# A change to a kernel

A Trainium2 kernel in Tile for eight cores. Each change is traced through the code before it is run; then its result is given, and at the end why.

## The reference

~~~python
import jax, jax.numpy as jnp
from jax import lax
import numpy as np
D_MODEL = 1024
BATCH = 1
SEQ = 512
DEPTH = 2
ATT_HEAD_DIM = 64
ATT_DIM = D_MODEL // 2
ATT_HEADS = ATT_DIM // ATT_HEAD_DIM
Q_BLOCK = 128
CONV_DIM = D_MODEL // 2
CONV_WIDTH = 3
POOL_WINDOWS = (2, 4, 8, 16)
N_POOL_GROUPS = len(POOL_WINDOWS)
POOL_DIM = D_MODEL // 2
POOL_GROUP_DIM = POOL_DIM // N_POOL_GROUPS
N_BRANCHES = 3
BRANCH_DIM = D_MODEL // 2
IN_COLS = 3 * ATT_DIM + 3 * CONV_DIM + POOL_DIM + N_BRANCHES * D_MODEL
PEER_HEADS = 8
N_KEYS = 128
N_EXPERTS = N_KEYS * N_KEYS
PEER_QUERY_DIM = 256
PEER_HALF_DIM = PEER_QUERY_DIM // 2
PEER_TOPK = 16
PEER_TOKEN_CHUNK = 128
PLE_DIM = 256
RMS_EPS = 1e-6
kernel_name = "hybrid_stickbreak_conv_pool_peer"
def rmsnorm(x, g):
    xf = x.astype(jnp.float32)
    y = xf * lax.rsqrt(jnp.mean(xf * xf, axis=-1, keepdims=True) + RMS_EPS)
    return (y * g.astype(jnp.float32)).astype(x.dtype)
def stick_breaking_attention(q, k, v):
    b, h, s, dh = q.shape
    nb = s // Q_BLOCK
    scale = dh ** -0.5
    q_blocks = q.reshape(b, h, nb, Q_BLOCK, dh).transpose(2, 0, 1, 3, 4)
    k_pos = jnp.arange(s)
    def block(args):
        blk, q_blk = args
        q_pos = blk * Q_BLOCK + jnp.arange(Q_BLOCK)
        mask = k_pos[None, :] < q_pos[:, None]
        z = jnp.einsum('bhqd,bhkd->bhqk', q_blk, k).astype(jnp.float32) * scale
        log_beta = jax.nn.log_sigmoid(z)
        log_stay = jnp.where(mask, jax.nn.log_sigmoid(-z), 0.0)
        log_remain = lax.cumsum(log_stay, axis=3, reverse=True) - log_stay
        w = jnp.where(mask, jnp.exp(log_beta + log_remain), 0.0)
        return jnp.einsum('bhqk,bhkd->bhqd', w.astype(v.dtype), v)
    out = lax.map(block, (jnp.arange(nb), q_blocks))
    return out.transpose(1, 2, 0, 3, 4).reshape(b, h, s, dh)
def causal_short_conv(u, w):
    s = u.shape[1]
    up = jnp.pad(u, ((0, 0), (CONV_WIDTH - 1, 0), (0, 0)))
    return sum(w[j] * up[:, j:j + s] for j in range(CONV_WIDTH))
def causal_pool_mixer(u, pool_w):
    s = u.shape[1]
    pos = jnp.arange(s)
    outs = []
    for gi, win in enumerate(POOL_WINDOWS):
        ug = u[..., gi * POOL_GROUP_DIM:(gi + 1) * POOL_GROUP_DIM].astype(jnp.float32)
        cs = jnp.cumsum(ug, axis=1)
        shifted = jnp.pad(cs, ((0, 0), (win, 0), (0, 0)))[:, :s]
        count = jnp.minimum(pos + 1, win).astype(jnp.float32)
        pooled = (cs - shifted) / count[None, :, None] - ug
        outs.append(jnp.einsum('bsc,cd->bsd', pooled.astype(u.dtype), pool_w[gi]))
    return jnp.concatenate(outs, axis=-1)
def peer_ffn(xn, w_query, sub_keys, expert_u, expert_v):
    b, s, d = xn.shape
    q = jnp.einsum('bsd,dn->bsn', xn, w_query).reshape(b, s, PEER_HEADS, 2, PEER_HALF_DIM)
    scores = jnp.einsum('bshpc,hpkc->bshpk', q, sub_keys).astype(jnp.float32)
    half_vals, half_idx = lax.top_k(scores, PEER_TOPK)
    cand_vals = (half_vals[..., 0, :, None] + half_vals[..., 1, None, :]).reshape(
        b, s, PEER_HEADS, PEER_TOPK * PEER_TOPK)
    cand_idx = (half_idx[..., 0, :, None] * N_KEYS + half_idx[..., 1, None, :]).reshape(
        b, s, PEER_HEADS, PEER_TOPK * PEER_TOPK)
    top_vals, top_pos = lax.top_k(cand_vals, PEER_TOPK)
    expert_idx = jnp.take_along_axis(cand_idx, top_pos, axis=-1)
    gates = jax.nn.softmax(top_vals, axis=-1)
    n_chunks = (b * s) // PEER_TOKEN_CHUNK
    n_sel = PEER_HEADS * PEER_TOPK
    xc = xn.reshape(n_chunks, PEER_TOKEN_CHUNK, d)
    ic = expert_idx.reshape(n_chunks, PEER_TOKEN_CHUNK, n_sel)
    gc = gates.reshape(n_chunks, PEER_TOKEN_CHUNK, n_sel).astype(xn.dtype)
    def chunk(args):
        x_t, i_t, g_t = args
        u = jnp.take(expert_u, i_t, axis=0)
        act = jax.nn.gelu(jnp.einsum('ted,td->te', u, x_t)) * g_t
        return jnp.einsum('te,ted->td', act, jnp.take(expert_v, i_t, axis=0))
    return lax.map(chunk, (xc, ic, gc)).reshape(b, s, d)
def setup_float32(seed: int = 0) -> dict:
    key = jax.random.key(0)
    ks = jax.random.split(key, 20)
    def nrm(k, shape, scale):
        return jax.random.normal(k, shape, jnp.float32) * scale
    return {
        "x": nrm(ks[0], (BATCH, SEQ, D_MODEL), 1.0),
        "p": nrm(ks[1], (DEPTH, BATCH, SEQ, PLE_DIM), 1.0),
        "norm_mix": 1.0 + nrm(ks[2], (DEPTH, D_MODEL), 0.02),
        "w_in": nrm(ks[3], (DEPTH, D_MODEL, IN_COLS), D_MODEL ** -0.5),
        "q_norm": 1.0 + nrm(ks[4], (DEPTH, ATT_HEAD_DIM), 0.02),
        "k_norm": 1.0 + nrm(ks[5], (DEPTH, ATT_HEAD_DIM), 0.02),
        "conv_w": nrm(ks[6], (DEPTH, CONV_WIDTH, CONV_DIM), CONV_WIDTH ** -0.5),
        "pool_w": nrm(ks[7], (DEPTH, N_POOL_GROUPS, POOL_GROUP_DIM, POOL_GROUP_DIM), POOL_GROUP_DIM ** -0.5),
        "pool_scale": 1.0 + nrm(ks[8], (DEPTH, POOL_DIM), 0.02),
        "w_branch": nrm(ks[9], (DEPTH, N_BRANCHES, BRANCH_DIM, D_MODEL), BRANCH_DIM ** -0.5),
        "w_out": nrm(ks[10], (DEPTH, D_MODEL, D_MODEL), D_MODEL ** -0.5),
        "norm_ffn": 1.0 + nrm(ks[11], (DEPTH, D_MODEL), 0.02),
        "w_query": nrm(ks[12], (DEPTH, D_MODEL, PEER_HEADS * PEER_QUERY_DIM), D_MODEL ** -0.5),
        "sub_keys": nrm(ks[13], (DEPTH, PEER_HEADS, 2, N_KEYS, PEER_HALF_DIM), PEER_HALF_DIM ** -0.5),
        "expert_u": nrm(ks[14], (DEPTH, N_EXPERTS, D_MODEL), D_MODEL ** -0.5),
        "expert_v": nrm(ks[15], (DEPTH, N_EXPERTS, D_MODEL), PEER_HEADS ** -0.5),
        "norm_ple": 1.0 + nrm(ks[16], (DEPTH, D_MODEL), 0.02),
        "w_ple_gate": nrm(ks[17], (DEPTH, D_MODEL, D_MODEL), D_MODEL ** -0.5),
        "w_ple_proj": nrm(ks[18], (DEPTH, PLE_DIM, D_MODEL), PLE_DIM ** -0.5),
    }
def reference_float32(x, p, norm_mix, w_in, q_norm, k_norm, conv_w, pool_w, pool_scale, w_branch,
              w_out, norm_ffn, w_query, sub_keys, expert_u, expert_v, norm_ple,
              w_ple_gate, w_ple_proj):
    b, s, _ = x.shape
    splits = np.cumsum([ATT_DIM, ATT_DIM, ATT_DIM, CONV_DIM, CONV_DIM, CONV_DIM, POOL_DIM])
    h = x
    for i in range(DEPTH):
        xn = rmsnorm(h, norm_mix[i])
        proj = jnp.einsum('bsd,dn->bsn', xn, w_in[i])
        q, k, v, cb, cc, cu, pu, gate_logits = jnp.split(proj, splits, axis=-1)
        def heads(t):
            return t.reshape(b, s, ATT_HEADS, ATT_HEAD_DIM).transpose(0, 2, 1, 3)
        qh = rmsnorm(heads(q), q_norm[i])
        kh = rmsnorm(heads(k), k_norm[i])
        att = stick_breaking_attention(qh, kh, heads(v))
        att = att.transpose(0, 2, 1, 3).reshape(b, s, ATT_DIM)
        conv = cb * causal_short_conv(cc * cu, conv_w[i])
        pool = causal_pool_mixer(pu, pool_w[i]) * pool_scale[i]
        branches = jnp.stack([att, conv, pool], axis=2)
        branch_d = jnp.einsum('bsjc,jcd->bsjd', branches, w_branch[i])
        gates = jax.nn.sigmoid(gate_logits.reshape(b, s, N_BRANCHES, D_MODEL))
        mixed = jnp.sum(gates * branch_d, axis=2)
        h = h + jnp.einsum('bsd,de->bse', mixed, w_out[i])
        h = h + peer_ffn(rmsnorm(h, norm_ffn[i]), w_query[i], sub_keys[i], expert_u[i], expert_v[i])
        ple_gate = jax.nn.sigmoid(jnp.einsum('bsd,de->bse', rmsnorm(h, norm_ple[i]), w_ple_gate[i]))
        h = h + ple_gate * jnp.einsum('bsr,rd->bsd', p[i], w_ple_proj[i])
    return h
_drawn_inputs = setup_float32
def setup_float32(seed=0):
    import zlib
    import numpy as np
    out = dict(_drawn_inputs(seed))
    spreads = {}
    factors = {'q_norm': 4.365, 'k_norm': 4.07, 'pool_scale': 2.696, 'norm_ple': 32.829}
    for name, (base, spread) in spreads.items():
        noise = np.random.default_rng([zlib.crc32(name.encode()), seed]).standard_normal(out[name].shape)
        drawn = base * np.exp(spread * noise) if base else spread * noise
        out[name] = __import__('jax').numpy.asarray(drawn.astype(out[name].dtype))
    for name, factor in factors.items():
        out[name] = (out[name] * factor).astype(out[name].dtype)
    return out
def setup_inputs():
    return {k: jnp.asarray(v).astype(jnp.bfloat16) for k, v in setup_float32(0).items()}
def reference(**inputs):
    out = reference_float32(**{k: v.astype(jnp.float32) for k, v in inputs.items()})
    return jax.tree.map(lambda v: v.astype(jnp.bfloat16), out)
~~~

## The kernel

This version passes the check below. Parts that the changes do not touch are left out, as marked.

~~~python
import numpy as np
import ml_dtypes
import concourse.bass as bass
import concourse.tile as tile
from concourse import mybir
F32 = mybir.dt.float32
BF = mybir.dt.bfloat16
F16 = mybir.dt.float16
I32 = mybir.dt.int32
ACT = mybir.ActivationFunctionType
ALU = mybir.AluOpType
GROUP = [list(range(8))]
CORES = ("core_a", "core_b", "hbm")
EPS = 1e-6
KEY_SCALE = 8000.0
KEY_TOP = 129500.0
KEY_FLOOR = 1500.0
def input_shard_spec():
    return {
        "conv_w": (None, None, CORES),
        "pool_w": (None, ("core_a", "core_b"), None, "hbm"),
        "pool_scale": (None, CORES),
        "expert_u": (None, CORES, None),
        "expert_v": (None, CORES, None),
        "w_branch": (None, None, None, CORES),
        "sub_keys": (None, CORES, None, None, None),
        "w_query": (None, None, CORES),
    }
# ... lines 29 to 52 left out
def kernel(tc: tile.TileContext, ins: dict, outs: list) -> None:
    nc = tc.nc
    V, A, G, PE, SP = nc.vector, nc.scalar, nc.gpsimd, nc.tensor, nc.sync
# ... lines 56 to 62 left out
    with tc.sbuf_pool(name="w", bufs=1) as W, tc.psum_pool(name="ps", bufs=1) as P:
        def psum(shape, u, dt=F32):
            return P.tile(shape, dt, name=f"c{u}", tag=f"c{u}", bufs=2)
        def psum_big(shape, dt=F32):
            return P.tile(shape, dt, name="hv", tag="hv", bufs=2)
        def psum_fill(shape, dt=F32):
            return P.tile(shape, dt, name="fl", tag="fl", bufs=2)
        def tmp(shape, dt, name, bufs=1):
            return W.tile(shape, dt, name=name, tag=name, bufs=bufs)
        x4 = []
        for t in range(4):
            x = W.tile([128, 1024], BF, name=f"x{t}", tag=f"ut{12 + t}")
            SP.dma_start(out=x[:], in_=ins["x"][0, t * 128 : t * 128 + 128, :])
            x4.append(x)
        cbf = W.tile([128, 256], BF, name="cbf")
        A.dma_start(out=cbf[:], in_=d_bf[:, :])
        identb, mean = cbf[:, 0:128], cbf[:, 128:256]
        cf = W.tile([128, f16c.shape[1]], F16, name="cf")
        A.dma_start(out=cf[:], in_=d_f16[:, :])
        sm = W.tile([58, 128], BF, name="sm")
        G.memset(sm[:], 0.0)
        for i, k in enumerate(("norm_mix", "norm_ffn", "norm_ple")):
            G.dma_start(out=sm[i * 16 : i * 16 + 16, :], in_=ins[k][:, :].rearrange("l (m p) -> (l m) p", p=128))
        G.dma_start(out=sm[48:50, 0:64], in_=ins["q_norm"][:, :])
        G.dma_start(out=sm[48:50, 64:128], in_=ins["k_norm"][:, :])
        G.dma_start(out=sm[50:56, 0:64], in_=ins["conv_w"][:, :, :].rearrange("l j c -> (l j) c"))
        G.dma_start(out=sm[56:58, 0:64], in_=ins["pool_scale"][:, :])
        C = {k: cf[:, a : a + n] for k, (a, n) in off.items()}
        iota = C["iota"].rearrange("p (i t) -> p i t", t=8)
        epst = W.tile([128, 3], F32, name="epst")
        V.memset(epst[:, 0:1], EPS)
        V.memset(epst[:, 1:2], -0.5 * KEY_TOP / KEY_SCALE)
        V.memset(epst[:, 2:3], 1.0)
        smp = psum_fill([128, 58], BF)
        PE.transpose(smp[:], sm[:], identb[0:58, 0:58])
        smt = W.tile([128, 58], F32, name="smt")
        V.tensor_copy(smt[:], smp[:])
        V.tensor_scalar(smt[0:64, 48:50], smt[0:64, 48:50], 0.125, None, ALU.mult)
        def newton(x, n):
            a = tmp([128, n], F32, f"na{n}", 2)
            r = tmp([128, n], F32, f"nr{n}", 2)
            V.tensor_scalar(r[:].bitcast(I32), x[:].bitcast(I32), -0.5, float(0x5F3759DF), ALU.mult, ALU.add)
            for _ in range(2):
                V.scalar_tensor_tensor(a[:], x[:], -0.5, r[:], ALU.mult, ALU.mult)
                V.tensor_tensor(a[:], a[:], r[:], ALU.mult)
                V.scalar_tensor_tensor(r[:], a[:], 1.5, r[:], ALU.add, ALU.mult)
            return r
        def first_norm(u):
            ss = tmp([128, 2], F32, "ss", 2)
            for t in range(2):
                sq = W.tile([128, 1024], BF, name="xsq", tag=f"ut{8 + u * 2 + t}")
                xt = x4[u * 2 + t]
                if t:
                    V.scalar_tensor_tensor(sq[:], xt[:], 1.0, xt[:], ALU.mult, ALU.mult, accum_out=ss[:, t : t + 1])
                else:
                    A.activation(sq[:], xt[:], ACT.Square, accum_out=ss[:, t : t + 1])
            x = tmp([128, 2], F32, "rx2", 2)
            V.tensor_scalar(x[:], ss[:], 1.0 / 1024.0, EPS, ALU.mult, ALU.add)
            r = newton(x, 2)
            X = W.tile([128, 8, 8, 32], F16, name=f"X{u}", tag=f"X{u}")
            for t in range(2):
                xn = W.tile([128, 1024], F16, name="xnat", tag=f"ut{4 + u * 2 + t}")
                V.tensor_scalar(xn[:], x4[u * 2 + t][:], r[:, t : t + 1], None, ALU.mult)
                pt = psum_big([128, 8, 128], F16)
                for m in range(8):
                    PE.transpose(pt[:, m, :], xn[:, m * 128 : m * 128 + 128], C["ident"])
                V.tensor_tensor(
                    X[:, t * 4 : t * 4 + 4, :, :].rearrange("p r m j -> p m r j"),
                    pt[:].rearrange("p m (r j) -> p m r j", r=4),
                    smt[:, 0:8].unsqueeze(2).unsqueeze(3).to_broadcast([128, 8, 4, 32]),
                    ALU.mult,
                )
            return X
        def load_own():
            w["xs"] = []
            for u in range(2):
                xs = W.tile([32, 1024], BF, name=f"xs{u}", tag="ex", bufs=2)
                SP.dma_start(out=xs[:], in_=ins["x"][0, bass.ds(pid * 32 + u * 256, 32), :])
                w["xs"].append(xs)
        def own_tokens():
            h = []
            for u in range(2):
                xs = w["xs"][u]
                pst = psum_big([128, 8, 32], BF)
                for m in range(8):
                    PE.transpose(pst[:, m, :], xs[:, m * 128 : m * 128 + 128], identb[0:32, 0:32])
                t = W.tile([128, 8, 32], F32, name=f"h{u}")
                V.tensor_copy(t[:], pst[:])
                h.append(t)
            return h
        def rms(which, l, u):
            o = which * 16 + l * 8
            sq = tmp([128, 8, 32], BF, "sq", 2)
            A.activation(sq[:], h[u][:], ACT.Square)
            hg = tmp([128, 8, 32], F32, "hg", 2)
            G.tensor_tensor(hg[:], h[u][:], smt[:, o : o + 8].unsqueeze(2).to_broadcast([128, 8, 32]), ALU.mult)
            ms = psum([128, 32], u)
            for m in range(8):
                PE.matmul(ms[:], lhsT=mean, rhs=sq[:, m, :], start=(m == 0), stop=(m == 7))
            x = tmp([128, 32], F32, "rx", 2)
            V.tensor_scalar(x[:], ms[:], EPS, None, ALU.add)
            r = newton(x, 32)
            xn = tmp([128, 8, 32], F16, "xn", 2)
            V.tensor_tensor(xn[:], hg[:], r[:].unsqueeze(1).to_broadcast([128, 8, 32]), ALU.mult)
            return xn
        def exchange(dst, src, u, **pattern):
            with tc.collective(
                replica_groups=GROUP, shared_outs=[dst[0]], sems=1, stream=f"u{u}"
            ) as cc:
                n = cc.remote_dma_broadcast_einops(dst[1], src, remote_sem=cc.sems[0], **pattern)
                cc.wait_inc(cc.sems[0], n or 16, acquire=[dst[0]])
        def allgather(xn, u):
            X = W.tile([128, 8, 8, 32], F16, name=f"X{u}", tag=f"X{u}")
            exchange((X[:], X[:]), xn[:], u, repeat="R p m t -> S p R m t")
            return X
        def v3(ap):
            return ap.rearrange("p (r j) -> p r j", r=8)
        def pace(first, behind):
            tc.add_manual_dep(
                first.ins, behind.ins.name, mybir.DependencyInfo(mybir.DependencyClass.Sync, mybir.DependencyReason.DATA),
                reason="pace",
            )
        def load_in(l, behind=None):
            w = {}
            w["win"] = win = W.tile([128, 8, 7, 128], BF, name="win", tag="win")
            wv = ins["w_in"][l, :, :].rearrange("(m p) n -> p m n", p=128)
            for i in (0, 1, 2, 3, 4, 5):
                t, o = ((0, 0), (0, 64), (1, 0), (1, 64), (2, 0), (2, 64))[i]
                d = SP.dma_start(out=win[:, :, t, o : o + 64], in_=wv[:, :, bass.ds(pid * 64 + i * 512, 64)])
                if behind:
                    pace(d, behind)
            SP.dma_start(out=win[:, :, 3, :], in_=wv[:, :, bass.ds((pid >> 1) * 128 + 3072, 128)])
            for b in range(3):
                SP.dma_start(out=win[:, :, 4 + b, :], in_=wv[:, :, bass.ds(pid * 128 + 3584 + b * 1024, 128)])
            w["pw"] = pw = W.tile([128, 64], BF, name="pw", tag="pw")
            SP.dma_start(out=pw[:], in_=ins["pool_w"][l, 0, :, :])
            return w
        def load_branch(l, w, rs):
            if "wb" not in w:
                w["wb"] = W.tile([128, 3, 4, 128], BF, name="wb", tag="wb")
            for r in rs:
                for b in range(3):
                    SP.dma_start(
                        out=w["wb"][r * 16 : r * 16 + 16, b, :, :],
                        in_=ins["w_branch"][l, b, r * 64 : r * 64 + 64, :].rearrange("(k p) d -> p k d", p=16),
                    )
        def load_query(l, w):
            w["wq"] = wq = W.tile([128, 8, 256], BF, name="wq", tag="wq")
            SP.dma_start(out=wq[:], in_=ins["w_query"][l, :, :].rearrange("(k p) n -> p k n", p=128))
            w["skn"] = skn = W.tile([128, 2, 128], BF, name="skn", tag="skn")
            SP.dma_start(out=skn[:], in_=ins["sub_keys"][l, 0, :, :, :].rearrange("t k c -> k t c"))
        def load_embed(l, w):
            for u in range(2):
                w[f"pn{u}"] = pn = W.tile([32, 256], BF, name=f"pn{u}", tag=f"pn{u}")
                SP.dma_start(out=pn[:], in_=ins["p"][l, 0, bass.ds(pid * 32 + u * 256, 32), :])
            w["wpp"] = wpp = W.tile([128, 2, 1024], BF, name="wpp", tag="wpp")
            SP.dma_start(out=wpp[:], in_=ins["w_ple_proj"][l, :, :].rearrange("(k p) n -> p k n", p=128))
        def load_wo(l, w):
            w["wo"] = wo = W.tile([128, 8, 1024], BF, name="wo", tag="wo")
            for k in range(0, 8, 4):
                SP.dma_start(
                    out=wo[:, k : k + 4, :],
                    in_=ins["w_out"][l, k * 128 : k * 128 + 512, :].rearrange("(k p) n -> p k n", p=128),
                )
        def mixer(l, u, w, st):
            win = w["win"]
            X = allgather(rms(0, l, u), u) if l else first_norm(u)
            yield
            def proj(ps, t):
                for m in range(8):
                    st["mm"] = PE.matmul(v3(ps), lhsT=win[:, m, t, :], rhs=X[:, :, m, :], start=(m == 0), stop=(m == 7))
            pqk = psum([128, 2, 256], u)
            proj(pqk[:, 0, :], 0)
            st["gate"] = st["mm"]
            sqk = tmp([128, 256], F16, "sqk")
            act = A.activation(sqk[:], pqk[:, 0, :], ACT.Square)
            with tc.issue_after(act.ins):
                act = A.preload_act_table_set("natural_log_exp_and_others")
            PE.matmul(pqk[:, 1, :], lhsT=C["blk"], rhs=sqk[:], start=True, stop=True)
            rk = tmp([128, 256], F32, "rk")
            with tc.issue_after(act.ins):
                A.activation(rk[:], pqk[:, 1, :], ACT.Ln, bias=epst[:, 0:1])
            A.activation(rk[:], rk[:], ACT.Exp, scale=-0.5)
            qT = tmp([64, 256], F16, "qT")
            kT = tmp([64, 256], F16, f"kT{u}")
            V.scalar_tensor_tensor(qT[:], pqk[0:64, 0, :], smt[0:64, 48 + l : 49 + l], rk[0:64, :], ALU.mult, ALU.mult)
            V.scalar_tensor_tensor(
                kT[:], pqk[64:128, 0, :], smt[64:128, 48 + l : 49 + l], rk[64:128, :], ALU.mult, ALU.mult
            )
            pvc = psum([128, 256], u)
            proj(pvc[:], 1)
            vT = tmp([64, 256], F16, "vT")
            A.copy(vT[:], pvc[0:64, :])
            cb = tmp([64, 256], F32, "cb")
            A.copy(cb[:], pvc[64:128, :])
            pv = psum([128, 2, 64], u, F16)
            for t in range(2):
# ... lines 260 to 262 left out
            st[f"kT{u}"], st[f"vn{u}"] = kT, vn
            BRs = tmp([64, 3, 256], F16, "BRs", 2)
            mask2 = C["mask"].unsqueeze(1).to_broadcast([128, 2, 128])
            def diag(ap):
                return ap[:, 0:384].rearrange("p (b q) -> p b q", b=3)[:, 0:3:2, :]
            banks = []
            for kind in ("tri", "low")[: u + 1]:
# ... lines 270 to 277 left out
                e = W.tile([128, 512], F32, name="e", tag="tm", bufs=3)
                A.activation(e[:, 0:n], z[:, 0:n], ACT.Abs)
                A.activation(e[:, 0:n], e[:, 0:n], ACT.Exp, scale=-1.0)
                A.activation(e[:, 0:n], e[:, 0:n], ACT.Ln, bias=epst[:, 2:3])
                sf = tmp([128, 512], F32, "sf", 2)
                V.scalar_tensor_tensor(sf[:, 0:n], z[:, 0:n], 0.0, e[:, 0:n], ALU.max, ALU.add)
                s16 = tmp([128, 512], F16, "s16", 2)
                if kind == "tri":
                    V.tensor_tensor(diag(s16), diag(sf), mask2, ALU.mult)
                    A.copy(s16[:, 128:256], sf[:, 128:256])
                else:
                    V.tensor_copy(s16[:], sf[:])
                banks.append((kind, n, z, sf, s16))
            po = psum([128, 256], u)
            first = True
            for kind, n, z, sf, s16 in banks:
                def acc(o, lhsT, rhs, stop=False):
                    PE.matmul(o, lhsT=lhsT, rhs=rhs, start=False, stop=stop, skip_group_check=True)
# ... lines 296 to 304 left out
                ag = W.tile([128, 512], F32, name="ag", tag="tm", bufs=3)
                V.tensor_tensor(ag[:, 0:n], z[:, 0:n], sf[:, 0:n], ALU.subtract)
                wt = tmp([128, 512], F16, "wt", 2)
                A.activation(wt[:, 0:n], ag[:, 0:n], ACT.Exp)
                vk = st[f"vn{u if kind == 'tri' else 0}"]
                if kind == "tri":
                    V.tensor_tensor(diag(wt), diag(wt), mask2, ALU.mult)
                last = kind == "low" or u == 0
                PE.matmul(po[0:64, :], lhsT=vk[:, 0, :], rhs=wt[:, 0:256], start=first, stop=False, skip_group_check=True)
                if kind == "tri":
                    PE.matmul(
                        po[0:64, 128:256], lhsT=vk[:, 1, :], rhs=wt[:, 256:384], start=False, stop=last, skip_group_check=True
                    )
                else:
                    PE.matmul(
                        po[0:64, :], lhsT=vk[:, 1, :], rhs=wt[:, 256:512], start=False, stop=last, skip_group_check=True
                    )
                first = False
            V.tensor_copy(BRs[:, 0, :], po[0:64, :])
            pcc = psum_fill([128, 256])
            proj(pcc[:], 2)
            cu = tmp([64, 256], F32, "cu")
            A.copy(cu[:], pcc[64:128, :])
            tcv = tmp([64, 258], F32, f"tcv{u}")
            if u == 0:
# ... lines 330 to 335 left out
            yc = tmp([64, 256], F32, "yc")
            V.tensor_scalar(yc[:], tcv[:, 0:256], smt[0:64, cw : cw + 1], None, ALU.mult)
            V.scalar_tensor_tensor(yc[:], tcv[:, 1:257], smt[0:64, cw + 1 : cw + 2], yc[:], ALU.mult, ALU.add)
            V.scalar_tensor_tensor(yc[:], tcv[:, 2:258], smt[0:64, cw + 2 : cw + 3], yc[:], ALU.mult, ALU.add)
            V.tensor_tensor(BRs[:, 1, :], yc[:], cb[:], ALU.mult)
            ppu = psum_fill([128, 2, 256])
            proj(ppu[:, 0, :], 3)
# ... lines 343 to 347 left out
            st["sA"] = sA
            A.copy(sA[:, 16:272], ppu[:, 0, :])
            sB = tmp([128, 272], F32, "sB")
            sC = tmp([128, 272], F32, "sC")
            cur, nxt, lo = sA, sB, 0
            for i in range(4):
                d = 1 << i
                lo += d
                V.scalar_tensor_tensor(
                    nxt[:, lo:272], cur[:, lo - d : 272 - d], cc_[:, i : i + 1], cur[:, lo:272], ALU.mult, ALU.add
                )
                cur, nxt = nxt, (sC if nxt is sB else sB)
# ... lines 360 to 362 left out
            PE.matmul(ppu[0:64, 1, :], lhsT=w["pw"][:], rhs=pl[:], start=True, stop=True)
            A.activation(BRs[:, 2, :], ppu[0:64, 1, :], ACT.Copy, scale=smt[0:64, 56 + l : 57 + l])
            BR = tmp([128, 4, 3, 256], F16, "BR")
            exchange(
                (BR[:], BR[:].rearrange("p k b t -> p k (b t)")), BRs[:].rearrange("p b t -> p (b t)"), u,
                repeat="R (k p) f -> S (R p) k f", sizes={"p": 16},
            )
            GT = tmp([128, 3, 256], F16, "GT")
            pg = psum_fill([128, 2, 256])
            for j in range(2):
                proj(pg[:, j, :], 4 + j)
            A.activation(GT[:, 0:2, :], pg[:], ACT.Tanh, scale=0.5)
            pg2 = psum_fill([128, 256])
            proj(pg2[:], 6)
            A.activation(GT[:, 2, :], pg2[:], ACT.Tanh, scale=0.5)
            yield
            tb = tmp([128, 3, 256], F16, "tb")
            for js in ((1, 2), (0,)):
                pb = psum([128, 2, 256], u)
                for jj, j in enumerate(js):
                    for k in range(4):
                        PE.matmul(pb[:, jj, :], lhsT=w["wb"][:, j, k, :], rhs=BR[:, k, j, :], start=(k == 0), stop=(k == 3))
                a, b = js[0], js[-1] + 1
                V.scalar_tensor_tensor(tb[:, a:b, :], GT[:, a:b, :], 1.0, pb[:, 0 : b - a, :], ALU.add, ALU.mult)
            mx = tmp([128, 256], F16, "mx")
            V.tensor_tensor(mx[:], tb[:, 1, :], tb[:, 2, :], ALU.add)
            V.tensor_tensor(mx[:], mx[:], tb[:, 0, :], ALU.add)
            MX = tmp([128, 8, 32], F16, "MX", 2)
            exchange((MX[:], MX[:]), v3(mx[:]), u, rearrange="R p S f -> S p R f")
            yield
            ph = psum([128, 8, 32], u)
            for m in range(8):
                for k in range(8):
                    PE.matmul(
                        ph[:, m, :], lhsT=w["wo"][:, k, m * 128 : m * 128 + 128], rhs=MX[:, k, :],
                        start=(k == 0), stop=(k == 7),
                    )
            V.scalar_tensor_tensor(h[u][:], ph[:], 0.5, h[u][:], ALU.mult, ALU.add)
            yield
        def route(l, u, w, st):
            xn = rms(1, l, u)
            X = allgather(xn, u)
# ... lines 405 to 413 left out
            qh = tmp([128, 2, 256], F16, "qh")
            A.copy(qh[:], pq[:])
            pz = psum([128, 2, 2, 128], u)
            for tl in range(2):
# ... lines 418 to 421 left out
            E = tmp([128, 2, 2, 128], F32, "E")
# ... lines 423 to 426 left out
            VI = tmp([128, 2, 2, 2, 16], F32, "VI")
# ... lines 428 to 443 left out
            CV = tmp([128, 4, 54], F32, "CV")
# ... lines 445 to 465 left out
            TK = tmp([128, 2, 16], F32, "TK")
# ... lines 467 to 473 left out
            TI = tmp([128, 3, 2, 16], I32, "TI")
# ... lines 475 to 478 left out
            TF = tmp([128, 2, 3, 16], F16, "TF")
# ... lines 480 to 497 left out
            IC = tmp([128, 3, 32], F16, "IC", 2)
            exchange((IC[:], IC[:]), v3(St[:]), u, rearrange="R (k p) S f -> S (R p) k f", sizes={"p": 16})
            yield
            if u == 0:
                st["Gs"] = W.tile([128, 2, 128, 32], F16, name="Gs", tag="wo")
            Gs = st["Gs"]
            for tb_ in range(4):
# ... lines 505 to 514 left out
                for jb in range(2):
                    p4 = psum([128, 4, 128], u)
                    for jj in range(4):
                        j = jb * 4 + jj
                        PE.matmul(p4[:, jj, :], lhsT=ab[1][:, :, j], rhs=ab[0][:, :, j], start=True, stop=True)
                    j = tb_ * 8 + jb * 4
                    A.copy(Gs[:, u, :, j : j + 4].rearrange("p i j -> p j i"), p4[:])
            GR = tmp([128, 8, 16, 32], F16, f"GR{u}")
            exchange(
                (GR[:], GR[:].rearrange("p r i j -> p r (i j)")), Gs[:, u].rearrange("p (s i) j -> p s (i j)", s=8), u,
                rearrange="R p S f -> S p R f",
            )
            st[f"GR{u}"] = GR
            yield
        def load_up(l, st, groups):
            for g in groups:
                tag = ("GR0", "GR1", "HA0", "HA1")[g]
                un = W.tile([128, 4, 1024], BF, name=f"un{g}", tag=tag)
                SP.dma_start(
                    out=un[:], in_=ins["expert_u"][l, g * 512 : g * 512 + 512, :].rearrange("(i p) d -> p i d", p=128)
                )
                st.setdefault("un", []).append(un)
        def experts_up(l, st):
            UT = []
            for i in range(16):
                un = st["un"][i // 4][:, i % 4, :]
                ut = W.tile([128, 8, 128], BF, name=f"ut{i}", tag=f"ut{i}")
                pt = psum_big([128, 8, 128], BF)
                with tc.issue_after(st["gate"].ins):
                    for m in range(8):
                        PE.transpose(pt[:, m, :], un[:, m * 128 : m * 128 + 128], identb)
                if i % 2:
                    A.copy(ut[:], pt[:])
                else:
                    V.tensor_copy(ut[:], pt[:])
                UT.append(ut)
            st["UT"] = UT
        def hidden(l, u, st):
            X, GR, UT = st[f"X{u}"], st[f"GR{u}"], st["UT"]
            HA = tmp([128, 16, 256], F16, f"HA{u}")
            for ip in range(8):
                ph = psum_big([128, 2, 256])
                for ii in range(2):
                    for m in range(8):
                        PE.matmul(
                            v3(ph[:, ii, :]), lhsT=UT[ip * 2 + ii][:, m, :], rhs=X[:, :, m, :], start=(m == 0), stop=(m == 7)
                        )
                st["act"] = A.activation(HA[:, ip * 2 : ip * 2 + 2, :], ph[:], ACT.Gelu_apprx_tanh)
            st[f"HA{u}"] = HA
        def masked(u, st):
            HA, GR = st[f"HA{u}"], st[f"GR{u}"]
            for ip in range(8):
                hv = HA[:, ip * 2 : ip * 2 + 2, :].rearrange("p i (r j) -> p i r j", r=8)
                V.tensor_tensor(
                    hv, hv, GR[:, :, ip * 2 : ip * 2 + 2, :].rearrange("p r i j -> p i r j"), ALU.mult
                )
        def load_down(l, w):
            Vt = []
            for i in range(16):
                t = W.tile([128, 1024], BF, name=f"vt{i}", tag=f"ut{i}")
                SP.dma_start(out=t[:], in_=ins["expert_v"][l, i * 128 : i * 128 + 128, :])
                Vt.append(t)
            w["Vt"] = Vt
            w["wpg"] = wpg = W.tile([128, 8, 1024], BF, name="wpg", tag="wo")
            for k in range(0, 8, 4):
                SP.dma_start(
                    out=wpg[:, k : k + 4, :],
                    in_=ins["w_ple_gate"][l, k * 128 : k * 128 + 512, :].rearrange("(k p) n -> p k n", p=128),
                )
        def experts_down(l, u, w, st):
            HA = st[f"HA{u}"]
            RS = W.tile([128, 8, 8, 32], F16, name="RS", tag="ex", bufs=2)
            for mh in range(2):
                pv = [(psum_big, psum_fill)[mh]([128, 2, 256]) for _ in range(2)]
                for i in range(16):
                    for mm in range(4):
                        m = mh * 4 + mm
                        PE.matmul(
                            pv[mm // 2][:, mm % 2, :], lhsT=w["Vt"][i][:, m * 128 : m * 128 + 128], rhs=HA[:, i, :],
                            start=(i == 0 and mm % 2 == 0), stop=(i == 15), skip_group_check=True,
                        )
                for q in range(2):
                    m = mh * 4 + q * 2
                    A.copy(
                        RS[:, :, m : m + 2, :].rearrange("p s m j -> p m s j"),
                        pv[q][:].rearrange("p m (s j) -> p m s j", s=8),
                    )
            Y = W.tile([128, 8, 8, 32], F16, name="Y", tag="ex", bufs=2)
            exchange(
                (Y[:], Y[:].rearrange("p r m j -> p r (m j)")), RS[:].rearrange("p s m j -> p s (m j)"), u,
                rearrange="R p S f -> S p R f",
            )
            py = psum([128, 8, 32], u)
            for r in range(8):
                PE.matmul(py[:], lhsT=C["ident"], rhs=Y[:, r], start=(r == 0), stop=(r == 7))
            V.tensor_tensor(h[u][:], h[u][:], py[:], ALU.add)
        def embed(l, u, w):
            xn = rms(2, l, u)
            pT = tmp([128, 2, 32], BF, "pT")
            ppt = psum([128, 2, 32], u, BF)
            for k in range(2):
                PE.transpose(ppt[:, k, :], w[f"pn{u}"][:, k * 128 : k * 128 + 128], identb[0:32, 0:32])
            V.tensor_copy(pT[:], ppt[:])
            pp = psum([128, 2, 8, 32], u)
            for m in range(8):
                for k in range(2):
                    PE.matmul(
                        pp[:, 0, m, :], lhsT=w["wpp"][:, k, m * 128 : m * 128 + 128], rhs=pT[:, k, :], start=(k == 0), stop=(k == 1)
                    )
            ps = tmp([128, 8, 32], F32, "pps")
            A.activation(ps[:], pp[:, 0], ACT.Copy, scale=0.5)
            for m in range(8):
                for k in range(8):
                    PE.matmul(
                        pp[:, 1, m, :], lhsT=w["wpg"][:, k, m * 128 : m * 128 + 128], rhs=xn[:, k, :], start=(k == 0), stop=(k == 7)
                    )
            tg = tmp([128, 8, 32], F32, "tg")
            A.activation(tg[:], pp[:, 1], ACT.Tanh, scale=0.5)
            V.scalar_tensor_tensor(tg[:], tg[:], 1.0, ps[:], ALU.add, ALU.mult)
            V.tensor_tensor(h[u][:], h[u][:], tg[:], ALU.add)
        def keys(w, st):
            st["skT"] = skT = tmp([128, 2, 128], BF, "skT")
            pk = psum([128, 2, 128], 0, BF)
            for t in range(2):
                PE.transpose(pk[:, t, :], w["skn"][:, t, :], identb)
            V.tensor_copy(skT[:], pk[:])
        w = load_in(0)
        cc_ = W.tile([128, 516], F32, name="cc_")
        SP.dma_start(out=cc_[:], in_=d_core[bass.ds(pid, 1), :].to_broadcast([128, 516]))
        ci = W.tile([128, 128], I32, name="ci")
        G.dma_start(out=ci[:], in_=d_i32[:, :])
        def store(u):
            hb = tmp([128, 8, 32], BF, "sq", 2)
            V.tensor_copy(hb[:], h[u][:])
            pf = psum([128, 2, 128], u, BF)
            for q in range(4):
                for mm in range(2):
                    PE.transpose(pf[q * 32 : q * 32 + 32, mm, :], hb[:, q * 2 + mm, :], identb, tile_position=(0, q * 32))
            ob = tmp([128, 256], BF, "ob", 2)
            V.tensor_copy(ob[:], pf[:].rearrange("p m d -> p (m d)"))
            AL = W.tile([128, 8, 256], BF, name=f"AL{u}", tag=f"X{u}")
            exchange((AL[:], AL[:]), ob[:], u, repeat="R p d -> S p R d")
            for q in range(4):
                SP.dma_start(
                    out=out[0, u * 256 : u * 256 + 256, q * 256 : q * 256 + 256].rearrange("(r j) d -> j r d", j=32),
                    in_=AL[q * 32 : q * 32 + 32, :, :],
                )
        st = {}
        mix = [mixer(0, u, w, st) for u in range(2)]
        next(mix[0])
        next(mix[1])
        load_up(0, st, (0,))
        load_branch(0, w, range(0, 4))
        load_up(0, st, (1,))
        load_branch(0, w, range(4, 8))
        load_query(0, w)
        load_own()
        load_wo(0, w)
        load_up(0, st, (2, 3))
        load_embed(0, w)
        for l in range(2):
            rt = [route(l, u, w, st) for u in range(2)]
            next(mix[0])
            next(mix[0])
            next(mix[1])
            if l == 0:
                h = own_tokens()
            next(mix[0])
            next(rt[0])
            next(mix[1])
            next(mix[1])
            next(rt[1])
            keys(w, st)
            next(rt[0])
            next(rt[0])
            next(rt[1])
            next(rt[1])
            experts_up(l, st)
            hidden(l, 0, st)
            if l == 0:
                wn, sn = load_in(1, st["act"]), {}
                load_query(1, wn)
                load_branch(1, wn, range(8))
            hidden(l, 1, st)
            for u in range(2):
                masked(u, st)
            load_down(l, w)
            if l == 0:
                load_up(1, sn, range(4))
                mix = [mixer(1, u, wn, sn) for u in range(2)]
            for u in range(2):
                experts_down(l, u, w, st)
                embed(l, u, w)
                if l == 0:
                    next(mix[u])
                else:
                    store(u)
            if l == 0:
                load_wo(1, wn)
                load_embed(1, wn)
                w, st = wn, sn
~~~

## The check

Each version is built for the chip and then run in the instruction-level simulator with its race detector on. The run must end, and the outputs must be finite and agree with the reference within bounds. A version can fail by a data race, a semaphore race, a deadlock, NaN or inf, wrong values, a read of memory that it has not written, or a refusal by the build. The simulator fills memory that was never written with NaN and refuses most reads of bytes that still belong to an earlier tile. Tile gives a tile its slot at its first write; tiles of one tag take their slots in the order in which the code first writes them, while other ready work may be reordered; a deadlock over slots is found when the kernel is built. The race detector takes semaphore waits and drains, with what follows from them, as order. Queue order serves between TensorE's matmuls and transposes, except in the row-tile case below; on another engine it does not order a compute instruction's write after an earlier compute instruction's read, whatever the distance. It also counts as data races, when nothing orders them, two engines on one PSUM bank and 32-partition quadrant, reads included; two matmuls from different row tiles of one tiling mode into one bank and quadrant; and two Pool instructions in which different Q7 cores both read or both write the same 16 partitions, the cores being counted from each operand's start partition. A wait on an engine's compute instruction covers its earlier compute instructions. Most reads of SBUF or PSUM bytes last written under another tensor's name are refused, padding included.

## Change 1, to the kernel above

~~~diff
--- before.py
+++ after.py
@@ -79,6 +79,7 @@
         identb, mean = cbf[:, 0:128], cbf[:, 128:256]
         cf = W.tile([128, f16c.shape[1]], F16, name="cf")
         A.dma_start(out=cf[:], in_=d_f16[:, :])
+        A.preload_act_table_set("natural_log_exp_and_others")
         sm = W.tile([58, 128], BF, name="sm")
         G.memset(sm[:], 0.0)
         for i, k in enumerate(("norm_mix", "norm_ffn", "norm_ple")):
@@ -182,6 +183,9 @@
                 first.ins, behind.ins.name, mybir.DependencyInfo(mybir.DependencyClass.Sync, mybir.DependencyReason.DATA),
                 reason="pace",
             )
+        def tables(name, behind):
+            with tc.issue_after(behind.ins):
+                A.preload_act_table_set(name)
         def load_in(l, behind=None):
             w = {}
             w["win"] = win = W.tile([128, 8, 7, 128], BF, name="win", tag="win")
@@ -191,9 +195,13 @@
                 d = SP.dma_start(out=win[:, :, t, o : o + 64], in_=wv[:, :, bass.ds(pid * 64 + i * 512, 64)])
                 if behind:
                     pace(d, behind)
+                if i > 1:
+                    load_branch(l, w, (i - 2,))
             SP.dma_start(out=win[:, :, 3, :], in_=wv[:, :, bass.ds((pid >> 1) * 128 + 3072, 128)])
             for b in range(3):
                 SP.dma_start(out=win[:, :, 4 + b, :], in_=wv[:, :, bass.ds(pid * 128 + 3584 + b * 1024, 128)])
+                load_branch(l, w, (4 + b,))
+            load_branch(l, w, (7,))
             w["pw"] = pw = W.tile([128, 64], BF, name="pw", tag="pw")
             SP.dma_start(out=pw[:], in_=ins["pool_w"][l, 0, :, :])
             return w
@@ -217,13 +225,15 @@
                 SP.dma_start(out=pn[:], in_=ins["p"][l, 0, bass.ds(pid * 32 + u * 256, 32), :])
             w["wpp"] = wpp = W.tile([128, 2, 1024], BF, name="wpp", tag="wpp")
             SP.dma_start(out=wpp[:], in_=ins["w_ple_proj"][l, :, :].rearrange("(k p) n -> p k n", p=128))
-        def load_wo(l, w):
+        def load_wo(l, w, behind=None):
             w["wo"] = wo = W.tile([128, 8, 1024], BF, name="wo", tag="wo")
             for k in range(0, 8, 4):
-                SP.dma_start(
+                d = SP.dma_start(
                     out=wo[:, k : k + 4, :],
                     in_=ins["w_out"][l, k * 128 : k * 128 + 512, :].rearrange("(k p) n -> p k n", p=128),
                 )
+                if behind:
+                    pace(d, behind)
         def mixer(l, u, w, st):
             win = w["win"]
             X = allgather(rms(0, l, u), u) if l else first_norm(u)
@@ -235,13 +245,10 @@
             proj(pqk[:, 0, :], 0)
             st["gate"] = st["mm"]
             sqk = tmp([128, 256], F16, "sqk")
-            act = A.activation(sqk[:], pqk[:, 0, :], ACT.Square)
-            with tc.issue_after(act.ins):
-                act = A.preload_act_table_set("natural_log_exp_and_others")
+            A.activation(sqk[:], pqk[:, 0, :], ACT.Square)
             PE.matmul(pqk[:, 1, :], lhsT=C["blk"], rhs=sqk[:], start=True, stop=True)
             rk = tmp([128, 256], F32, "rk")
-            with tc.issue_after(act.ins):
-                A.activation(rk[:], pqk[:, 1, :], ACT.Ln, bias=epst[:, 0:1])
+            A.activation(rk[:], pqk[:, 1, :], ACT.Ln, bias=epst[:, 0:1])
             A.activation(rk[:], rk[:], ACT.Exp, scale=-0.5)
             qT = tmp([64, 256], F16, "qT")
             kT = tmp([64, 256], F16, f"kT{u}")
@@ -305,7 +312,7 @@
                 ag = W.tile([128, 512], F32, name="ag", tag="tm", bufs=3)
                 V.tensor_tensor(ag[:, 0:n], z[:, 0:n], sf[:, 0:n], ALU.subtract)
                 wt = tmp([128, 512], F16, "wt", 2)
-                A.activation(wt[:, 0:n], ag[:, 0:n], ACT.Exp)
+                st["exp"] = A.activation(wt[:, 0:n], ag[:, 0:n], ACT.Exp)
                 vk = st[f"vn{u if kind == 'tri' else 0}"]
                 if kind == "tri":
                     V.tensor_tensor(diag(wt), diag(wt), mask2, ALU.mult)
@@ -320,7 +327,7 @@
                         po[0:64, :], lhsT=vk[:, 1, :], rhs=wt[:, 256:512], start=False, stop=last, skip_group_check=True
                     )
                 first = False
-            V.tensor_copy(BRs[:, 0, :], po[0:64, :])
+            st[f"att{u}"] = V.tensor_copy(BRs[:, 0, :], po[0:64, :])
             pcc = psum_fill([128, 256])
             proj(pcc[:], 2)
             cu = tmp([64, 256], F32, "cu")
@@ -371,19 +378,23 @@
             pg = psum_fill([128, 2, 256])
             for j in range(2):
                 proj(pg[:, j, :], 4 + j)
-            A.activation(GT[:, 0:2, :], pg[:], ACT.Tanh, scale=0.5)
+            ge = tmp([128, 3, 256], F32, "ge")
+            A.activation(ge[:, 0:2, :], pg[:], ACT.Exp, scale=-1.0)
             pg2 = psum_fill([128, 256])
             proj(pg2[:], 6)
-            A.activation(GT[:, 2, :], pg2[:], ACT.Tanh, scale=0.5)
+            A.activation(ge[:, 2, :], pg2[:], ACT.Exp, scale=-1.0)
+            V.tensor_scalar(ge[:], ge[:], 1.0, None, ALU.add)
+            with nc.allow_low_precision("gates in fp16"):
+                V.reciprocal(GT[:], ge[:])
             yield
             tb = tmp([128, 3, 256], F16, "tb")
             for js in ((1, 2), (0,)):
                 pb = psum([128, 2, 256], u)
                 for jj, j in enumerate(js):
                     for k in range(4):
-                        PE.matmul(pb[:, jj, :], lhsT=w["wb"][:, j, k, :], rhs=BR[:, k, j, :], start=(k == 0), stop=(k == 3))
+                        st["mm"] = PE.matmul(pb[:, jj, :], lhsT=w["wb"][:, j, k, :], rhs=BR[:, k, j, :], start=(k == 0), stop=(k == 3))
                 a, b = js[0], js[-1] + 1
-                V.scalar_tensor_tensor(tb[:, a:b, :], GT[:, a:b, :], 1.0, pb[:, 0 : b - a, :], ALU.add, ALU.mult)
+                V.tensor_tensor(tb[:, a:b, :], GT[:, a:b, :], pb[:, 0 : b - a, :], ALU.mult)
             mx = tmp([128, 256], F16, "mx")
             V.tensor_tensor(mx[:], tb[:, 1, :], tb[:, 2, :], ALU.add)
             V.tensor_tensor(mx[:], mx[:], tb[:, 0, :], ALU.add)
@@ -393,11 +404,11 @@
             ph = psum([128, 8, 32], u)
             for m in range(8):
                 for k in range(8):
-                    PE.matmul(
+                    st["mm"] = PE.matmul(
                         ph[:, m, :], lhsT=w["wo"][:, k, m * 128 : m * 128 + 128], rhs=MX[:, k, :],
                         start=(k == 0), stop=(k == 7),
                     )
-            V.scalar_tensor_tensor(h[u][:], ph[:], 0.5, h[u][:], ALU.mult, ALU.add)
+            V.tensor_tensor(h[u][:], h[u][:], ph[:], ALU.add)
             yield
         def route(l, u, w, st):
             xn = rms(1, l, u)
@@ -526,21 +537,23 @@
             )
             st[f"GR{u}"] = GR
             yield
-        def load_up(l, st, groups):
+        def load_up(l, st, groups, behind=None):
             for g in groups:
                 tag = ("GR0", "GR1", "HA0", "HA1")[g]
                 un = W.tile([128, 4, 1024], BF, name=f"un{g}", tag=tag)
-                SP.dma_start(
+                d = SP.dma_start(
                     out=un[:], in_=ins["expert_u"][l, g * 512 : g * 512 + 512, :].rearrange("(i p) d -> p i d", p=128)
                 )
+                if behind:
+                    pace(d, behind)
                 st.setdefault("un", []).append(un)
-        def experts_up(l, st):
-            UT = []
-            for i in range(16):
+        def experts_up(l, st, g):
+            UT = st.setdefault("UT", [])
+            for i in range(g * 4, g * 4 + 4):
                 un = st["un"][i // 4][:, i % 4, :]
                 ut = W.tile([128, 8, 128], BF, name=f"ut{i}", tag=f"ut{i}")
                 pt = psum_big([128, 8, 128], BF)
-                with tc.issue_after(st["gate"].ins):
+                with tc.issue_after(st["mm"].ins):
                     for m in range(8):
                         PE.transpose(pt[:, m, :], un[:, m * 128 : m * 128 + 128], identb)
                 if i % 2:
@@ -548,7 +561,6 @@
                 else:
                     V.tensor_copy(ut[:], pt[:])
                 UT.append(ut)
-            st["UT"] = UT
         def hidden(l, u, st):
             X, GR, UT = st[f"X{u}"], st[f"GR{u}"], st["UT"]
             HA = tmp([128, 16, 256], F16, f"HA{u}")
@@ -607,7 +619,7 @@
             py = psum([128, 8, 32], u)
             for r in range(8):
                 PE.matmul(py[:], lhsT=C["ident"], rhs=Y[:, r], start=(r == 0), stop=(r == 7))
-            V.tensor_tensor(h[u][:], h[u][:], py[:], ALU.add)
+            st[f"sum{u}"] = V.tensor_tensor(h[u][:], h[u][:], py[:], ALU.add)
         def embed(l, u, w):
             xn = rms(2, l, u)
             pT = tmp([128, 2, 32], BF, "pT")
@@ -622,15 +634,17 @@
                         pp[:, 0, m, :], lhsT=w["wpp"][:, k, m * 128 : m * 128 + 128], rhs=pT[:, k, :], start=(k == 0), stop=(k == 1)
                     )
             ps = tmp([128, 8, 32], F32, "pps")
-            A.activation(ps[:], pp[:, 0], ACT.Copy, scale=0.5)
+            A.copy(ps[:], pp[:, 0])
             for m in range(8):
                 for k in range(8):
                     PE.matmul(
                         pp[:, 1, m, :], lhsT=w["wpg"][:, k, m * 128 : m * 128 + 128], rhs=xn[:, k, :], start=(k == 0), stop=(k == 7)
                     )
             tg = tmp([128, 8, 32], F32, "tg")
-            A.activation(tg[:], pp[:, 1], ACT.Tanh, scale=0.5)
-            V.scalar_tensor_tensor(tg[:], tg[:], 1.0, ps[:], ALU.add, ALU.mult)
+            A.activation(tg[:], pp[:, 1], ACT.Exp, scale=-1.0)
+            V.tensor_scalar(tg[:], tg[:], 1.0, None, ALU.add)
+            V.reciprocal(tg[:], tg[:])
+            V.tensor_tensor(tg[:], tg[:], ps[:], ALU.mult)
             V.tensor_tensor(h[u][:], h[u][:], tg[:], ALU.add)
         def keys(w, st):
             st["skT"] = skT = tmp([128, 2, 128], BF, "skT")
@@ -664,52 +678,57 @@
         next(mix[0])
         next(mix[1])
         load_up(0, st, (0,))
-        load_branch(0, w, range(0, 4))
+        load_query(0, w)
+        load_wo(0, w)
         load_up(0, st, (1,))
-        load_branch(0, w, range(4, 8))
-        load_query(0, w)
         load_own()
-        load_wo(0, w)
-        load_up(0, st, (2, 3))
-        load_embed(0, w)
         for l in range(2):
             rt = [route(l, u, w, st) for u in range(2)]
             next(mix[0])
+            if l == 0:
+                load_up(0, st, (2, 3), st["att0"])
             next(mix[0])
             next(mix[1])
+            if l == 1:
+                load_wo(1, w, st["gate"])
+            load_embed(l, w)
+            tables("gelu_apprx_tanh_and_others", st["exp"])
+            experts_up(l, st, 0)
             if l == 0:
                 h = own_tokens()
             next(mix[0])
+            experts_up(l, st, 1)
             next(rt[0])
             next(mix[1])
+            experts_up(l, st, 2)
             next(mix[1])
+            experts_up(l, st, 3)
             next(rt[1])
             keys(w, st)
             next(rt[0])
             next(rt[0])
             next(rt[1])
             next(rt[1])
-            experts_up(l, st)
             hidden(l, 0, st)
             if l == 0:
                 wn, sn = load_in(1, st["act"]), {}
                 load_query(1, wn)
-                load_branch(1, wn, range(8))
             hidden(l, 1, st)
+            tables("natural_log_exp_and_others", st["act"])
             for u in range(2):
                 masked(u, st)
             load_down(l, w)
             if l == 0:
-                load_up(1, sn, range(4))
+                load_up(1, sn, (0, 1, 2))
                 mix = [mixer(1, u, wn, sn) for u in range(2)]
             for u in range(2):
                 experts_down(l, u, w, st)
                 embed(l, u, w)
                 if l == 0:
+                    if u:
+                        load_up(1, sn, (3,), st["sum1"])
                     next(mix[u])
                 else:
                     store(u)
             if l == 0:
-                load_wo(1, wn)
-                load_embed(1, wn)
                 w, st = wn, sn
~~~

### Trace

1. The diff, hunk by hunk:
- Top: a table preload of `natural_log_exp_and_others` on ScalarE.
- `tables`: a preload behind a given instruction.
- `load_in`: `load_branch` calls are spread between the `win` DMAs (tag `wb`).
- `load_wo` and `load_up`: optional `pace` (tags `wo`, `GR0`..`HA1`).
- `mixer`: the old preload and its two edges go. `st["exp"]`, `st["att{u}"]` and more `st["mm"]` are recorded. The gates become `Exp`, +1, reciprocal through new `ge` [128,3,256] F32. The factors `1.0 +` and `0.5` go.
- `experts_up`: four tiles a call, behind `st["mm"]`.
- `experts_down`: records `sum{u}`.
- `embed`: `Tanh` becomes `Exp(-x)`, +1, reciprocal, product. The 0.5 on `ps` goes.
- Driver: loads and `experts_up` calls move, and `load_up` is split (0,1,2) and (3).

2. Is `wb` filled whole before it is read? In `load_in`, i = 2,3,4,5 give `(i - 2,)` = 0,1,2,3; b = 0,1,2 gives 4,5,6; then 7. Each r writes partitions 16r..16r+15, so all 128 are written. The tile is made once by `if "wb" not in w`. `load_branch` is defined further down, but `w = load_in(0)` runs after both definitions. For layer 1 the tag `wb` holds layer 0's tile, whose last readers are the `pb` matmuls of `mixer(0, 1)`, traced before `load_in(1, ...)`. This closes.

3. Are the new `st` names set before use? `st["att0"]` is read after the second `next(mix[0])`, whose body sets it. `st["exp"]` and `st["gate"]` are read after the second-stage `next(mix[1])`, which sets both. In layer 1 `st` is `sn`, the dict the layer-1 mixers hold. `st["sum1"]` is read after `experts_down(0, 1, ...)`, in the same dict `st`. `un` is appended in order 0,1,2,3 in both layers, so `st["un"][i // 4]` matches. Calls g = 0..3 append 16 tiles to `UT` before `hidden`.

4. Can the paced loads form a cycle? In layer 0, un2 and un3 wait for `att0`. It needs `win`, X0 and constants, whose DMAs are all traced earlier. What follows on SP is `load_embed`, which `att0` does not need. In layer 1 `load_wo` waits for `gate` of `mixer(1, 1)`, which needs `win` and X1; neither comes from a later SP load. un3 (tag `HA1`) waits for `sum1` and for the readers of HA1 in `experts_down(0, 1)`; its own reader is `experts_up(1, 3)`. un2 takes `HA0`, free after `experts_down(0, 0)`, which issues no SP load. No cycle is seen.

5. Does tag `wo` keep its order? Layer 0: wo, Gs, wpg. Layer 1: wo is first written after wpg, whose last reader is `embed(0, 1)`. It is read by the fourth stage of the mixers, and only then does `route` write Gs. The move of `load_wo(1)` lies after stage 3 of mix[0] and before its stage 4. `load_embed(1)` refills `pn0`, `pn1`, `wpp` after `embed(0, *)` and before `embed(1, *)`. Both are fine.

6. Do the earlier `experts_up` calls upset `hv` and `ut`? In layer 0, ut4..15 formerly hold xnat, xsq and x, all last used in `first_norm`. In layer 1 they hold `vt`, last read in `experts_down(0, 1)`. Each `pt` is drained by `A.copy` or `V.tensor_copy` into such a free slot, so the two `hv` slots turn over; `own_tokens` takes one in between and frees it by its copy. GR0 needs un0 released, and `experts_up(l, 0)` now comes before it. Part of `route` and the `z` lines are left out; no use of `hv` there is guessed at.

7. Table loads: the edge from `act` to the `Ln` goes. The Trainium skill says that a back-end pass normally puts a load before every activation that needs one, so a preload in the wrong place costs time. The set name for gelu is not listed in full there; it is left open.

8. Operands: `V.tensor_tensor(tb, GT, pb)` has one PSUM input; `h[u]` plus `ph` likewise. Reciprocal to `GT` in F16 sits in a low-precision block. `ge` adds 3072 bytes a partition; the total cannot be formed.

9. Algebra: formerly (tanh(x/2)+1)·pb, then 0.5 in `h`; now 1/(1+exp(-x))·pb and plain addition. Equal. In `embed`, 0.5·pp·(tanh+1) equals pp/(1+exp(-x)). Equal in exact arithmetic.

10. Range of the mixer `Exp`: gate logits are a norm of gain about 1 times weights of scale 1024^-0.5, so their spread is about 1. Over some 1.5 million logits a layer the extreme is near 5 or 6, and exp(6) is about 400. Safe in F32, and the gate is in F16's range.

11. Range of the `embed` `Exp`: does the same hold for `A.activation(tg[:], pp[:, 1], ACT.Exp, scale=-1.0)`? The `xn` there carries `norm_ple`, and the reference sets `'norm_ple': 32.829`. `w_ple_gate` has scale 1024^-0.5, so the logits have spread about 32.8. F32 exp overflows above about 88.7, that is for logits below -88.7, or -2.7 spreads: about 0.35% of values. A layer has 512·1024 = 524288 logits, so near 1800 of them; a core's [128, 8, 32] tile of 32768 has over a hundred. The extremes reach about -150, and exp(150) is about 1e65. The `Tanh` it replaces saturated at ±1.

12. What becomes of the infinity? +1 keeps inf; `V.reciprocal(tg, tg)` gives 0; 0·`ps` is 0; `h` stays finite, and the true gate is below 1e-38. So the output would be right if intermediate infinities were let through. The check names "NaN or inf" as a fault besides finite outputs. The skill describes a high saturation cubic for large inputs without giving its value for exp, so a large finite result is conceivable; a simulator's F32 exp most plausibly gives inf in `tg`.

13. Weighing: the loads, slots, names and algebra close on the printed lines. The one strong fault is the overflow in `embed`, met in layer 0 at the first `embed(0, 0, w)` on every schedule. The forecast is inf on the way, with a pass as the alternative if it is tolerated.

Verdict before the run: it produces NaN or inf (chance of passing: 27 in 100).

### Result

The version produced NaN or inf.

~~~text
concourse.bass_interp.WorkerFailure: Worker process crashed during simulation: 1 (exit code 1), 3 (exit code 1), 4 (exit code 1), 5 (exit code 1), 6 (exit code 1), 7 (exit code 1), 8 (exit code 1)
Worker 1 raised bass_rust.NonfiniteError: dt.float32@c0_1937_set+256:[[512, 128], [1, 256]]_acted has 114 nonfinite elements, 0.347900390625%
(The other workers' errors are in this exception's `raised`, and on stderr.)
~~~

## Trying a fix

Step 11 found this. Worker 1's `c0_1937` at +256, [1, 256] on 128 partitions, is `pp[:, 1]` for u = 0; 114 of 32768 is 0.3479%, as estimated. The logit needs a lower bound before `ACT.Exp`; step 10 clears the mixer's `ge`.

~~~diff
--- before.py
+++ after.py
@@ -642,5 +642,6 @@
                     )
             tg = tmp([128, 8, 32], F32, "tg")
-            A.activation(tg[:], pp[:, 1], ACT.Exp, scale=-1.0)
+            V.tensor_scalar(tg[:], pp[:, 1], -80.0, None, ALU.max)
+            A.activation(tg[:], tg[:], ACT.Exp, scale=-1.0)
             V.tensor_scalar(tg[:], tg[:], 1.0, None, ALU.add)
             V.reciprocal(tg[:], tg[:])
~~~

With logits at least -80, exp gives at most about 5.5e34, and the reciprocal stays near 1.8e-35, a normal F32 number; the true gate there is as negligible. No tile or bank is added, and VectorE has one PSUM input. The risk is a later fault hidden so far: a race among the moved loads and `experts_up` calls, or accuracy. The build already passed, so a pass is likely. Chance of passing: 85 in 100.

The patched version passed the check.

The run confirms that bounding the logit at -80 in `embed` removes the infinities, and no other fault shows; the patched version was not run on a chip. The patch keeps the intermediate finite, but it mainly quiets the check: the value reaching `h` hardly changes. It adds no order beyond the data's own and keeps the change whole; it costs one more VectorE instruction per `embed`. The mixer's `ge` stays unclamped, and passed so on these inputs.

## Why change 1 failed

The deciding rule comes from the message: a nonfinite result of an `A.activation` is an error, even where the outputs would be finite. Before the change `ACT.Tanh` protected these lines, since it saturates at ±1 whatever the logit.

On a chip the gate would likely come out as zero as it should, not run, so only the checker objects.

The trace in hindsight. The forecast was right. Step 11 decided it, by testing the new `Exp` against the `norm_ple` factor.

The result settles step 12's doubt whether the simulator's exp gives a large finite value: it gave nonfinite elements. Step 13's `embed(0, 0, w)` is only partly shown: tag `c0` fixes u = 0, while layer 0 is likely, not printed.

Step 10's bound on the mixer gates is consistent with the runs: the patched version leaves those lines unclamped and passed. Step 6 is wrong in a detail: `own_tokens` takes two `hv` tiles, one for each `u`, not one. Each is freed by its copy, so the slots still turn over. Step 6 left the hidden parts of `route` and `z` open, and step 7 the gelu set name; the patched version keeps both.

To carry over. When a sigmoid built on `Tanh` is rewritten as 1/(1+`Exp`(-x)), work out the range of x from the reference's input scales, and look for a clamp before `Exp` wherever x can fall below about -88.
